# A change to a kernel

A Trainium2 kernel in raw Bass. Each change is traced through the code before it is run; then its result is given, and at the end why.

## The inputs

From the reference program:

~~~python
D_MODEL = 1024
BATCH = 1
SEQ = 512
DEPTH = 1
CHUNK = 64
D_MIX = D_MODEL
HEAD_DIM = 64
ATT_WIDTH = 3 * D_MIX // 8
ATT_HEADS = ATT_WIDTH // HEAD_DIM
ATT_PAST_CHUNKS = 8
ATT_BAND = (ATT_PAST_CHUNKS + 1) * CHUNK
REL_CLIP = 128
ML_WIDTH = 3 * D_MIX // 8
ML_HEADS = ML_WIDTH // HEAD_DIM
CONV_WIDTH = 4
GLA_WIDTH = D_MIX - ATT_WIDTH - ML_WIDTH
GLA_HEADS = 4
GLA_DV = GLA_WIDTH // GLA_HEADS
GLA_DK = GLA_DV // 2
GLA_KW = GLA_HEADS * GLA_DK
GLA_RANK = 16
GLA_TAU = 16.0
IN_SPLITS = (ATT_WIDTH, ATT_WIDTH, ATT_WIDTH, ATT_WIDTH,
             ML_WIDTH, ML_WIDTH, ML_WIDTH, ML_WIDTH, ML_HEADS, ML_HEADS, ML_WIDTH,
             GLA_KW, GLA_KW, GLA_WIDTH, GLA_RANK, GLA_WIDTH)
D_IN = sum(IN_SPLITS)
EPS = 1e-6
NEG = -1e30
DEPTH_2 = 2
MEM_LEN = 256
N_MIXERS = 3
N_MIX_HEADS = 12
MIX_WIDTH = N_MIX_HEADS * HEAD_DIM
N_MEM_HEADS = 4
MEM_WIDTH = N_MEM_HEADS * HEAD_DIM
OUT_WIDTH = MIX_WIDTH + MEM_WIDTH
Q_BLOCK = 128
MLA_Q_RANK = 256
MLA_KV_RANK = 128
def setup_inputs(seed=0):
    out = dict(first_inputs(seed))
    for name, value in second_inputs(seed + 1).items():
        if name != "x":
            out[name + "_2"] = value
    return out
def setup_inputs(seed=0):
    import zlib
    import numpy as np
    out = dict(_drawn_inputs(seed))
    spreads = {}
    factors = {'b_alpha': 3.353,
     'rel_bias': 8.0,
     'mem_norm_2': 8.0,
     'mem_q_gain_2': 8.0,
     'mem_k_gain_2': 8.0,
     'fox_q_gain_2': 3.997,
     'fox_k_gain_2': 4.813,
     'mla_qa_norm_2': 8.0,
     'mla_kva_norm_2': 5.508,
     'mla_q_gain_2': 8.0,
     'mla_k_gain_2': 8.0,
     'ffn_conv_b_2': 5.606}
    for name, (base, spread) in spreads.items():
        noise = np.random.default_rng([zlib.crc32(name.encode()), seed]).standard_normal(out[name].shape)
        drawn = base * np.exp(spread * noise) if base else spread * noise
        out[name] = jnp.asarray(drawn.astype(out[name].dtype))
    for name, factor in factors.items():
        out[name] = (out[name] * factor).astype(out[name].dtype)
    return out
~~~

## The kernel

This version passes the check below. Parts that the changes do not touch are left out, as marked.

~~~python
import itertools
from contextlib import ExitStack, contextmanager
import numpy as np
import concourse.bass as bass
from concourse import mybir
F32 = mybir.dt.float32
F32R = mybir.dt.float32r
BF16 = mybir.dt.bfloat16
I32 = mybir.dt.int32
ALU = mybir.AluOpType
ACT = mybir.ActivationFunctionType
AX = mybir.AxisListType.X
MUL, ADD, SUB, MAX, MIN = ALU.mult, ALU.add, ALU.subtract, ALU.max, ALU.min
P = 128
# ... lines 15 to 68 left out
OFFSET = {}
_at = 0
for _key, _c in CHUNKS.items():
# ... lines 72 to 81 left out
class Signal:
    def __init__(self, K, sem):
        self.K, self.sem, self.n = K, sem, 0
    def up(self, *names, frees=(), by=1):
        self.n += by
        for name in names:
            assert self.K.counting or self.K.value[name] == (self, self.n), name
            self.K.value[name] = (self, self.n)
        for name in frees:
            self.K.freed.setdefault(name, {})[id(self)] = (self, self.n)
        return self.sem, by
    def last(self):
        return self, self.n
class Waits:
    def __init__(self, e, K):
        self.e, self.K, self.seen = e, K, {}
    def wait_ge(self, signal, value):
        if value > self.seen.get(id(signal), 0):
            self.seen[id(signal)] = value
            self.e.wait_ge(signal.sem, value)
class Ring:
    def __init__(self, K, buffers, place=None):
        self.K, self.buffers, self.place, self.n = K, buffers, {} if place is None else place, 0
        K.rings.append(self)
# ... lines 106 to 111 left out
    def take(self, q, name):
        b = self.buffers[self.n % len(self.buffers)]
        self.n += 1
        self.place[name] = b
        return b.take(q, name)
    def __getitem__(self, name):
        return self.place.get(name, self.buffers[0]).t
class Buffer:
    def __init__(self, K, t, after=()):
        self.K, self.t, self.after, self.holder = K, t, after, None
    def take(self, q, name):
        if self.holder is not None:
            for signal, value in self.K.freed.get(self.holder, {}).values():
                q.wait_ge(signal, value)
            assert self.K.counting or self.holder in self.K.freed, (self.holder, name)
        else:
            for event in self.after:
                q.wait_ge(*self.K.at(event))
        self.holder = name
        return self.t
class Counted:
    def then_inc(self, sem, by):
        return self
class Counting:
    ins = Counted()
    def wait_ge(self, sem, value):
        pass
# ... lines 139 to 144 left out
    def at(self, name):
        if self.counting:
            return self.value.get(name, (self.pe, 0))
        return self.value[name]
    def bank(self, name):
        return self.in_bank.get(name, self.RA.buffers[0]).t
# ... lines 151 to 173 left out
def sp_load(e, q, K):
# ... lines 175 to 178 left out
    src = K.d["wts"][OFFSET[key]:OFFSET[key] + P * w].rearrange("(p w) -> p w", p=P)
    if i >= 3:
        q.wait_ge(*K.at(("wlo", i - 3)))
    e.dma_start(K.stage[i % 3][:, 0:w], src).then_inc(*K.wts_in[i % 3].up(("staged", i), by=16))
# ... lines 183 to 205 left out
        K.nhi, K.hi_at = (i + 1, 0) if last else (i, p.stop)
# ... lines 207 to 214 left out
        K.nlo, K.lo_at = (i + 1, 0) if last else (i, p.stop)
# ... lines 216 to 219 left out
class Parts:
    def __init__(self, gen, hi, lo, base=0):
        self.gen, self.hi, self.lo, self.base = gen, hi, lo, base
def pe_fm(e, q, K, key, x, kt, n, ring=None, rows=P, name=None, mid=None):
    i, hi, lo = K.chunk(q, *key)
    o = (ring or K.RA).take(q, name or key)[0:rows, 0:n]
    for k in range(kt):
        q.wait_ge(*K.at((x.gen, "hi", k)))
        q.wait_ge(*K.at((x.gen, "lo", k)))
# ... lines 229 to 232 left out
def pe_tm(e, q, K, key, g, x, tiles, cols, mid=None):
    outs = []
    i, hi, lo = K.chunk(q, key, g, 0)
    for c in range(tiles):
        outs.append(K.RA.take(q, (key, g, "c", c))[:, 0:cols])
        for k in range(4):
            q.wait_ge(*K.at((x.gen, "hi", k)))
            q.wait_ge(*K.at((x.gen, "lo", k)))
# ... lines 241 to 247 left out
    for c in range(tiles):
        for k in range(4):
            q.wait_ge(*K.at((x.gen, "hi", k + 4)))
            q.wait_ge(*K.at((x.gen, "lo", k + 4)))
# ... lines 252 to 255 left out
def pe_tiles(e, q, K, key, g, x, tiles, cols, extra=None, soon=False):
    two = [K.chunk(q, key, g, half) for half in range(2)]
    def products(c, half):
# ... lines 259 to 262 left out
        for k in range(4 * half, 4 * half + 4):
            q.wait_ge(*K.at((x.gen, "hi", k)))
            q.wait_ge(*K.at((x.gen, "lo", k)))
# ... lines 266 to 279 left out
def pe_turn(e, q, K, name, src, tiles, ring=None):
    b = (ring or K.RA).take(q, name)
    for c in range(tiles):
        z = e.transpose(b[:, c * P:(c + 1) * P], src(c), K.ident[:])
    z.then_inc(*K.pe.up(name))
def act_hi(e, q, K, name, bank, hi, scale=None):
# ... lines 286 to 291 left out
def dve_lo(e, q, K, name, bank, made, lo, hi, scale=None):
# ... lines 293 to 299 left out
def act_rstd(e, q, K, name, o, i, n, frees=()):
    e.activation(o, i, ACT.Ln, scale=1.0 / n, bias=K.epsc[0:i.shape[0], 0:1]).then_inc(*K.act.up((name, "ln"), frees=frees))
    q.wait_ge(*K.at((name, "ln")))
    e.activation(o, o, ACT.Exp, scale=-0.5).then_inc(*K.act.up(name))
def act_token_squares(e, q, K, name, src, tiles, at, loaded):
    for c in range(tiles):
        for hf in range(2):
            t = K.tmp.take(q, (name, "junk", c, hf))
            q.wait_ge(*K.at((loaded, c)))
            e.activation(t[:], src[:, c, hf * 512:(hf + 1) * 512], ACT.Square,
# ... lines 310 to 323 left out
    def mset(name, ap, v, after=None):
# ... lines 325 to 355 left out
def sp_init(e, q, K):
# ... lines 357 to 364 left out
    for hh in range(6):
        src = K.d["rel_ext"][hh:hh + 1, 1:513]
        skew = bass.AP(tensor=src.tensor, offset=src.offset, ap=[[1, P], [1, 512]])
# ... lines 368 to 474 left out
def act_sigmoid_ln(e, q, K, name, t, src, made):
    q.wait_ge(*K.at(made))
    e.activation(t, src, ACT.Exp, scale=-1.0).then_inc(*K.act.up((name, "exp")))
    q.wait_ge(*K.at((name, "exp")))
    e.activation(t, t, ACT.Ln, bias=1.0).then_inc(*K.act.up((name, "ln")))
def act_sigmoid(e, q, K, name, t, src, made):
    act_sigmoid_ln(e, q, K, name, t, src, made)
    q.wait_ge(*K.at((name, "ln")))
    e.activation(t, t, ACT.Exp, scale=-1.0).then_inc(*K.act.up((name, "sig")))
def act_den(e, q, K):
# ... lines 485 to 512 left out
    e.activation(K.gts[0:12, :], b[0:12, :], ACT.Identity, bias=K.bg[:, 0:1]).then_inc(*K.act.up("gts"))
# ... lines 514 to 524 left out
    for c in range(4):
        if c == 0:
            t = K.tmp.take(q, "al")
            q.wait_ge(*K.at("alrow"))
            e.activation(t[:], K.bank("alrow")[:], ACT.Identity, bias=K.col("b_alpha")).then_inc(
# ... lines 530 to 548 left out
    for c in range(4):
# ... lines 550 to 553 left out
        e.activation(K.G[:, c, :], K.G[:, c, :], ACT.Ln, bias=1.0).then_inc(*K.act.up(("mo", "ln", c)))
# ... lines 555 to 588 left out
def dve_den(e, q, K):
# ... lines 590 to 625 left out
    for c in range(4):
# ... lines 627 to 638 left out
        if c == 2:
            q.wait_ge(*K.at("aj"))
            e.tensor_tensor_scan(K.Am, ones6, K.aj[:], 0.0, MUL, MAX).then_inc(*K.dve.up("Am"))
# ... lines 642 to 727 left out
        q.wait_ge(*K.at(("gg", "silu", c)))
        q.wait_ge(*K.pool.last())
        e.tensor_tensor(K.gg[:, c, :], K.gg[:, c, :], K.ggn[:], MUL).then_inc(*K.pool.up(("gg", c)))
        yield
def pool_masks(e, q, K):
    q.wait_ge(*K.at(("att", "fin", 2)))
    q.wait_ge(*K.pool.last())
    for i, b in enumerate(K.kl.buffers + K.ql.buffers):
        q.wait_ge(*K.pool.last())
        e.memset(b.t[:], 0.0).then_inc(*K.pool.up("levels0" if i == 3 else ("levels0", i)))
    q.wait_ge(*K.pool.last())
    e.memset(K.msk[:], 0.0).then_inc(*K.pool.up("msk0"))
    for li in range(2, 7):
        s = 64 >> li
        nb = P // (2 * s)
        v4 = K.msk[:, li - 2, :].rearrange("p (a b s) -> p a b s", a=nb, b=2)[:, :, 1, :]
        q.wait_ge(*K.pool.last())
        e.memset(v4, 1.0).then_inc(*K.pool.up(("msk", li, 0)))
        q.wait_ge(*K.at(("msk", li, 0)))
        e.affine_select(out=v4, in_=v4, pattern=[[-2 * s, nb], [0, s]], compare_op=ALU.is_ge, fill=0.0, base=0,
                        channel_multiplier=1).then_inc(*K.pool.up(("msk", li, 1)))
        q.wait_ge(*K.at(("msk", li, 1)))
        e.affine_select(out=v4, in_=v4, pattern=[[2 * s, nb], [0, s]], compare_op=ALU.is_ge, fill=0.0, base=s - 1,
                        channel_multiplier=-1).then_inc(*K.pool.up(("msk", li)))
        if li > 3:
            pool_decay(e, q, K, DECAYS[li - 4])
        yield
def sp_again(e, q, K):
    x = K.d["x"].rearrange("a (c p) n -> p (a c) n", p=P)
    mem = K.d["mem_2"].rearrange("a (c p) n -> p (a c) n", p=P)
    q.wait_ge(*K.at(("ml", "y", 5)))
    e.dma_start(K.fgr[:], K.d["final_g"].rearrange("(a n) -> a n", a=1).to_broadcast([P, D])).then_inc(
        *K.late_in.up("fgr", by=16))
    yield
    q.wait_ge(*K.at(("gl", "B", LEVELS[-1], 3)))
    for c in range(4):
        e.dma_start(K.xt[:, c, :], x[:, c, :]).then_inc(*K.again_in.up(*["x2_in"] * (c == 3), by=16))
    q.wait_ge(*K.at(("gl", "O", 3)))
    for c in range(2):
        e.dma_start(K.memt[:, c, :], mem[:, c, :]).then_inc(*K.mem_in[c].up(("mem_in", c), by=16))
    yield
class Head:
    def __init__(self, q, k, v, width, ready, v_ready, causal=False, bias=None, prep=None, low=None, add=None,
                 paired=False, tri=None, factor=None):
        self.q, self.k, self.v, self.width, self.ready, self.v_ready = q, k, v, width, ready, v_ready
# ... lines 773 to 779 stand in the diff
        self.out_bank = out_bank
        self.items = []
        for h in range(0, len(heads), 2):
            order = [(i, s) for i in range(4) for s in range(2)] if heads[h].paired else [(i, s) for s in range(2) for i in range(4)]
            self.items += [(h + s, i) for i, s in order]
        if given:
            assert sorted(given) == sorted(self.items)
            self.items = given
        self.first = {h: min(t for t, item in enumerate(self.items) if item[0] == h) for h in range(len(heads))}
        self.begin = {min(self.first[h], self.first[h + 1]): h // 2 for h in range(0, len(heads), 2)}
        self.last = [max(t for t, item in enumerate(self.items) if item[0] // 2 == p) for p in range(len(heads) // 2)]
        self.given, self.pta = given, pta
        self.steps = range(-2, len(self.items) + 8)
    def n(self, t):
# ... lines 794 to 802 stand in the diff
                return self.heads[h].prep, "qk"[t - t0 + 4]
        return None
    def done(self, t):
        return self.last.index(t) if t in self.last else None
    def turned_on_act(self, t):
        return self.st is not None or (self.pta is not None and self.items[t][0] < 4)
    def post(self, t):
        return self.done(t - 7) if self.gen else None
# ... lines 811 to 817 stand in the diff
                q.wait_ge(*K.at(r))
            z[t] = e.matmul(b[:, 0:n], H.q(i), H.k(n), start=True, stop=not (H.causal or H.low or H.add or H.tri))
        for t, i, H, n, b in at:
            if H.low:
                e.matmul(b[:, 0:n], H.q(i), H.low(i, n)[1], start=False, stop=False)
        for t, i, H, n, b in at:
            if H.low:
                z[t] = e.matmul(b[:, 0:n], H.low(i, n)[0], H.k(n), start=False, stop=not (H.causal or H.add or H.tri))
        for t, i, H, n, b in at:
            if H.add:
                e.matmul(b[:, 0:n], *H.add(n), start=False, stop=False)
            if H.causal:
                q.wait_ge(*K.at("maskb"))
                z[t] = e.matmul(b[:, n - P:n], K.identb[:], K.maskb[:], start=False, stop=True)
        for part in range(2):
            for t, i, H, n, b in at:
                if H.tri:
                    o = n - P + 64 * part
                    z[t] = e.matmul(b[:, o:o + 64], *H.tri(part), start=False, stop=part == 1)
        for t, i, H, n, b in at:
            z[t].then_inc(*K.pe.up((A.name, "S", t), frees=H.prep(None) if H.prep and i == 3 else ()))
    def turn(t):
        n = A.n(t)
        b = A.T.take(q, (A.name, "T", t))
        q.wait_ge(*K.at((A.name, "P", t)))
        for j in range(n // P):
            z = e.transpose(b[:, j * P:(j + 1) * P], A.P[A.name, "P", t][:, j * P:(j + 1) * P], K.ident[:])
        z.then_inc(*K.pe.up((A.name, "T", t), frees=[(A.name, "P", t)]))
    def pv(t):
        h, i = A.items[t]
        n = A.n(t)
        if t in A.begin:
            A.O.go_on_at(A.out_bank(h // 2))
            A.O.take(q, (A.name, "O", h // 2))
        at = ((h % 2) * 4 + i) * 64
        o = K.bank((A.name, "O", h // 2))[:, at:at + 64]
        q.wait_ge(*K.at((A.name, "pt", t)))
        for j in range(n // P):
            for r in A.heads[h].v_ready(j):
                q.wait_ge(*K.at(r))
            z = e.matmul(o, A.pt[A.name, "pt", t][:, j * P:(j + 1) * P], A.heads[h].v(j), start=j == 0, stop=j == n // P - 1)
        z.then_inc(*K.pe.up((A.name, "pv", t), frees=[(A.name, "pt", t)]))
# ... lines 860 to 866 stand in the diff
            pv(t - 5)
        p = A.post(t)
        if p is not None:
            q.wait_ge(*K.at((A.name, "fin", p)))
            b = A.T.take(q, (A.name, "yT", p))
            for c in range(4):
                z = e.transpose(b[:, c * P:(c + 1) * P], A.y[A.name, "y", p][:, c, :], K.ident[:])
            z.then_inc(*K.pe.up((A.name, "yT", p), frees=[(A.name, "y", p)]))
        if A.prep(t):
            prep, which = A.prep(t)
            name, src, nz = prep(which)
            b = A.R.take(q, (name, "T"))
            for r in nz:
                q.wait_ge(*K.at(r))
            for c in range(4):
                z = e.transpose(b[0:96, c * P:(c + 1) * P], src(c), K.ident[:])
            z.then_inc(*K.pe.up((name, "T")))
        if late:
            score(A.scored(t))
        yield
def act_att(e, q, K, A):
    N = len(A.items)
    def soft(t):
# ... lines 890 to 896 stand in the diff
            m = A.mx[:, h, i:i + 1]
            q.wait_ge(*K.at(made))
            q.wait_ge(*K.at((A.name, "mx0", t)))
            e.activation(m, m, ACT.Identity, scale=factor).then_inc(*K.act.up((A.name, "mx", t)))
# ... lines 901 to 907 stand in the diff
        if 3 <= t <= N + 2 and A.turned_on_act(t - 3):
            n = A.n(t - 3)
            o = (A.pt if A.pta is None else A.pta).take(q, (A.name, "pt", t - 3))
            act_evac(e, q, K, (A.name, "pt", t - 3), (A.name, "T", t - 3), o[:, 0:n], K.bank((A.name, "T", t - 3))[:, 0:n])
        if A.prep(t):
            prep, which = A.prep(t)
            name, scale, r = prep(which + "h")
            hi = K.mring[which].take(q, name)
            for x in r:
                q.wait_ge(*K.at(x))
            q.wait_ge(*K.at((name, "T")))
            e.activation(hi[0][:], K.bank((name, "T"))[0:96, :], ACT.Identity, scale=scale).then_inc(*K.act.up((name, "hi")))
        p = A.post(t)
        if p is not None:
            kt = (p + 6) % 8
            act_hi(e, q, K, (A.gen, "hi", kt), (A.name, "yT", p), K.hhi[:, kt, :])
        yield
def dve_att(e, q, K, A):
    N = len(A.items)
    def soft(t):
        h, i = A.items[t]
        n, m = A.n(t), A.mx[:, h, i:i + 1]
        if A.heads[h].bias:
            s = A.st.take(q, (A.name, "s", t))
            q.wait_ge(*K.at("U"))
            q.wait_ge(*K.at((A.name, "S", t)))
            e.tensor_tensor_reduce(s[:, 0:n], K.bank((A.name, "S", t))[:, 0:n], A.heads[h].bias(n), 1.0, -3e38, ADD, MAX,
                                   m).then_inc(*K.dve.up((A.name, "mx0", t), frees=[(A.name, "S", t)]))
# ... lines 936 to 943 stand in the diff
        rr = A.rs[:, 2 * p:2 * p + 2, :]
        if tiles[0] == 0:
            q.wait_ge(*K.at((A.name, "pv", A.last[p])))
            e.reciprocal(rr, rr).then_inc(*K.dve.up((A.name, "rr", p)))
            if A.y is not None:
                A.y.take(q, (A.name, "y", p))
            q.wait_ge(*K.at((A.name, "rr", p)))
        for i in tiles:
            ov = b[:, :].rearrange("p (h i n) -> p h i n", h=2, i=4)[:, :, i, :]
            e.tensor_tensor(A.out(p, i), ov, rr[:, :, i:i + 1].to_broadcast([P, 2, 64]), MUL).then_inc(
                *K.dve.up((A.name, "fin", p) if i == 3 else (A.name, "fin", p, i), frees=[(A.name, "O", p)] * (i == 3)))
    late = 0 if A.st is not None else 1
    for t in A.steps:
        if late <= t < N + late:
            soft(t - late)
        p = A.post(t - 1)
        if p is not None:
            kt = (p + 6) % 8
            dve_lo(e, q, K, (A.gen, "lo", kt), (A.name, "yT", p), (A.gen, "hi", kt), K.hlo[:, kt, :], K.hhi[:, kt, :])
        if 3 <= t <= N + 2 and not A.turned_on_act(t - 3):
            n = A.n(t - 3)
            o = A.pt.take(q, (A.name, "pt", t - 3))
            dve_evac(e, q, K, (A.name, "pt", t - 3), (A.name, "T", t - 3), o[:, 0:n], K.bank((A.name, "T", t - 3))[:, 0:n])
        if A.prep(t - 1):
            prep, which = A.prep(t - 1)
            name, scale, r = prep(which + "h")
            hi, lo = K.mring[which][name]
            q.wait_ge(*K.at((name, "hi")))
            e.scalar_tensor_tensor(out=lo[:], in0=K.bank((name, "T"))[0:96, :], scalar=scale, in1=hi[:].bitcast(F32),
                                   op0=MUL, op1=SUB).then_inc(*K.dve.up((name, "lo"), frees=[(name, "T")]))
        for wait, tiles in ((6, (2, 3)), (5, (0, 1))):
            if A.done(t - wait) is not None:
                finish(A.done(t - wait), tiles)
        yield
def att_heads(K):
    def head(h):
        hf, m = half(h), h // 2
        def bias(n):
            base = K.U[:, h, n - 1:n]
            return bass.AP(tensor=base.tensor, offset=base.offset, ap=[base.ap[0], [-1, n]])
        return Head(lambda i: K.aqh[hf, m, i * P:(i + 1) * P], lambda n: K.akh[hf, m, 0:n],
                    lambda j: K.av[:, j, h * 64:(h + 1) * 64], lambda i: P * (i + 1),
                    [("aqh", m), ("aql", m), ("akh", m), ("akl", m)], lambda j: [("av", j)], bias=bias,
                    low=lambda i, n: (K.aql[hf, m, i * P:(i + 1) * P], K.akl[hf, m, 0:n]), paired=True)
    return [head(h) for h in range(6)]
def act_log_sigmoid(e, q, K, name, src, rows):
    t = K.tmp.take(q, (name, "ls"))[0:rows, :]
    q.wait_ge(*K.at((name, "pre")))
    e.activation(t, src, ACT.Abs).then_inc(*K.act.up((name, "abs")))
# ... lines 993 to 995 left out
    e.activation(t, t, ACT.Ln, bias=1.0).then_inc(*K.act.up((name, "ln")))
def dve_log_sigmoid(e, q, K, name, src, rows):
    q.wait_ge(*K.at((name, "ln")))
    e.scalar_tensor_tensor(out=src, in0=src, scalar=0.0, in1=K.tmp[name, "ls"][0:rows, :], op0=MIN, op1=SUB).then_inc(
# ... lines 1000 to 1007 left out
def pe_ml(e, q, K):
    for u in range(ML_STEPS):
# ... lines 1010 to 1015 left out
        at = [(h, J, K.RS1.take(q, ("ml", "S", h, J))) for h, J in ml_pair(u)]
        for h, J, b in at:
# ... lines 1018 to 1020 left out
            e.matmul(b[:, 0:n], K.cqk[half(h), 3 + h // 2, J * P:(J + 1) * P], K.cqk[half(h), h // 2, J * P:T],
                     start=True, stop=True).then_inc(*K.pe.up(("ml", "S", h, J)))
# ... lines 1023 to 1037 left out
def act_ml(e, q, K):
    for u in range(ML_STEPS):
        for h, J in ml_pair(u):
# ... lines 1041 to 1045 left out
            e.activation(t[:, 0:n], K.bank(("ml", "A", h))[:, J * P:T], ACT.Exp, scale=-1.0,
                         bias=K.acol[:, J, h:h + 1]).then_inc(
# ... lines 1048 to 1062 left out
def dve_ml(e, q, K):
    for u in range(ML_STEPS):
        for h, J in ml_pair(u):
# ... lines 1066 to 1069 left out
            q.wait_ge(*K.at(("ml", "S", h, J)))
            q.wait_ge(*K.at(("ml", "d", h, J)))
            e.scalar_tensor_tensor(out=K.scs["ml", "s", h][:, OFF[J]:OFF[J] + n], in0=K.bank(("ml", "S", h, J))[:, 0:n],
                                   scalar=0.125, in1=K.dts["ml", "d", h, J][:, 0:n], op0=MUL, op1=MUL).then_inc(
                *K.dve.up(("ml", "s", h, J), frees=[("ml", "S", h, J), ("ml", "d", h, J)]))
        for h in range(6):
            if u == ml_out(h):
# ... lines 1077 to 1079 left out
                e.tensor_tensor(den.unsqueeze(2), den.unsqueeze(2), K.ecol[:, :, h:h + 1], MAX).then_inc(
# ... lines 1081 to 1086 left out
            if u == ml_out(h) + 1:
                q.wait_ge(*K.at(("ml", "q", h)))
                e.tensor_reduce(K.small[:, 32 + 4 * h:36 + 4 * h],
                                K.tmp["ml", "q", h][:, 0:256].rearrange("p (i n) -> p i n", i=4),
                                AX, ADD).then_inc(*K.dve.up(("ml", "qsum", h), frees=[("ml", "q", h)]))
# ... lines 1092 to 1115 left out
def dve_level(e, q, K, li):
# ... lines 1117 to 1128 left out
    else:
        J = li - 8
# ... lines 1131 to 1142 left out
def act_level(e, q, K, li):
# ... lines 1144 to 1151 left out
    else:
        J = li - 8
        q.wait_ge(*K.at(("gl", "nref", li)))
        e.activation(t[:, 0:P], K.bT[:, J * P:(J + 1) * P], ACT.Exp, scale=-1.0,
                     bias=K.bT[:, J * P + 127:J * P + 128]).then_inc(*K.act.up(("gl", "e0", li)))
        e.activation(t[:, P:T - J * P], K.bT[:, (J + 1) * P:T], ACT.Exp, bias=K.nref[:, J:J + 1]).then_inc(
# ... lines 1158 to 1166 left out
def pe_gla(e, q, K):
# ... lines 1168 to 1208 left out
    for i in range(4):
        b = K.RG.take(q, ("gl", "O", i))
        for h in range(4):
            o = b[:, h * 64:(h + 1) * 64]
            for J in range(i):
                q.wait_ge(*K.at(("gl", "AX", J, h)))
# ... lines 1215 to 1227 left out
    at = slice(32 * a, 32 * a + 32)
    return K.ATT[at, :, :, at], K.ATD[at]
def act_gla(e, q, K):
    for at_i, li in enumerate(LEVELS):
        if li >= 8:
            n = (11 - li) * P
            q.wait_ge(*K.at(("ml", "y", 5)))
            for h in (0, 2):
                act_evac(e, q, K, ("gl", "AX", li - 8, h), ("gl", "B", li, h), K.AXT[li - 8][:, h, :], K.bank(("gl", "B", li, h))[:, 0:n])
# ... lines 1237 to 1259 left out
def dve_masks(e, q, K):
    for li in (7, 2, 3, 4, 5, 6):
        if li < 7:
            q.wait_ge(*K.at(("msk", li)))
        src = K.msk[:, li - 2, :] if li < 7 else K.ident[:]
        e.tensor_reduce(K.cut[:, li - 2, :], src.rearrange("p (a n) -> p n a", a=4), AX, ADD).then_inc(*K.dve.up(("cut", li)))
# ... lines 1266 to 1273 left out
def dve_gla(e, q, K):
    for at_i, li in enumerate(LEVELS):
        for h in range(4):
            b = K.bank(("gl", "B", li, h))
            if li >= 8:
                n = (11 - li) * P
                q.wait_ge(*K.at(("ml", "y", 5)))
                if h % 2:
                    dve_evac(e, q, K, ("gl", "AX", li - 8, h), ("gl", "B", li, h), K.AXT[li - 8][:, h, :], b[:, 0:n])
# ... lines 1283 to 1314 left out
    for i in range(4):
# ... lines 1316 to 1318 left out
        e.tensor_reduce(K.small[:, 64 + 4 * i:68 + 4 * i], K.tmp["gl", "sq", i][:, 0:256].rearrange("p (h n) -> p h n", h=4),
                        AX, ADD).then_inc(*K.dve.up(("gl", "sum", i), frees=[("gl", "sq", i)]))
# ... lines 1321 to 1375 left out
def act_wo1(e, q, K):
# ... lines 1377 to 1387 left out
    for n, (gi, c) in enumerate(ITEMS):
# ... lines 1389 to 1391 left out
        if gi == 0 and c == 2:
            act_token_squares(e, q, K, "mem", K.memt, 2, 160, "mem_in")
            q.wait_ge(*K.at(("mem", "sum")))
# ... lines 1395 to 1421 left out
def dve_wo1(e, q, K):
# ... lines 1423 to 1431 left out
    for n, (gi, c) in enumerate(ITEMS):
# ... lines 1433 to 1439 left out
        if gi == 0 and c == 2:
            dve_token_sums(e, q, K, "mem", 2, 160)
# ... lines 1442 to 1456 left out
    r, rs = K.small[:, 136:140], K.small[:, 140:144]
    q.wait_ge(*K.at(("wo1", "w", 2, 3, "sum")))
    e.tensor_reduce(K.small[:, 128:136].rearrange("p (c v) -> p c v", c=4), K.sqs, AX, ADD).then_inc(*K.dve.up(("wo1", "sums")))
    q.wait_ge(*K.at(("wo1", "r")))
    e.tensor_tensor(rs, K.small[:, 129:136:2], r, MUL).then_inc(*K.dve.up(("wo1", "sums1")))
    q.wait_ge(*K.at(("wo1", "sums1")))
    e.tensor_tensor(rs, rs, r, MUL).then_inc(*K.dve.up(("wo1", "sums2")))
    q.wait_ge(*K.at(("wo1", "s")))
    e.tensor_tensor(rs, rs, r, MUL).then_inc(*K.dve.up(("wo1", "rs")))
    yield
    q.wait_ge(*K.at(("wo1", "rs")))
# ... lines 1468 to 1483 left out
def act_square(e, q, K, s, k, parts=None):
# ... lines 1485 to 1513 left out
    name, at = GAINS[s]
    e.activation(K.xu[0][:, m, :], K.xT[:, m, :], ACT.Identity, scale=K.col(name, at + m)).then_inc(*K.act.up((("u", s), "hi", m)))
def dve_scaled(e, q, K, s, m):
    name, at = GAINS[s]
# ... lines 1518 to 1520 left out
def pe_norm(e, q, K, s):
    x = Parts(("u", s), *K.xu)
    K.RA.go_on_at(0)
    for n, key in enumerate(PAIRS[s]):
        i, hi, lo = K.chunk(q, *key)
        o = K.RA.take(q, key)
        for k in range(8):
            q.wait_ge(*K.at((x.gen, "hi", k)))
            q.wait_ge(*K.at((x.gen, "lo", k)))
# ... lines 1530 to 1534 left out
def act_norm(e, q, K, s, gen):
# ... lines 1536 to 1538 left out
    for k in range(8):
        if k == 4:
            yield
        q.wait_ge(*K.at((gen, "n", k)))
        e.copy(K.hhi[:, k, :], K.tmpd[gen, k][:]).then_inc(*K.act.up((gen, "hi", k)))
    yield
def dve_norm(e, q, K, s, gen):
    def low(k):
        q.wait_ge(*K.at((gen, "hi", k)))
        e.tensor_tensor(K.hlo[:, k, :], K.tmpd[gen, k][:], K.hhi[:, k, :].bitcast(F32), SUB).then_inc(
            *K.dve.up((gen, "lo", k), frees=[(gen, k)]))
    gname, g0 = GAINS[s]
    for k in range(8):
        if k == 4:
            yield
        t = K.tmpd.take(q, (gen, k))
        q.wait_ge(*K.at(("rb", s)))
        e.scalar_tensor_tensor(out=t[:], in0=K.xT[:, k, :], scalar=K.col(gname, g0 + k), in1=K.hold["rb", s][:], op0=MUL,
                               op1=MUL).then_inc(*K.dve.up((gen, "n", k)))
# ... lines 1558 to 1573 left out
    at = FV[g][0] - 1536
    n = min(FV[g][1], 768 - at)
    return K.fv[:, c, at:at + n], n
def pe_fox(e, q, K):
    x = Parts("h2", K.hhi, K.hlo)
    def values(g, c, part, chunk):
# ... lines 1580 to 1582 left out
        for k in range(k0, k0 + kt):
            q.wait_ge(*K.at((x.gen, "hi", k)))
            q.wait_ge(*K.at((x.gen, "lo", k)))
# ... lines 1586 to 1638 left out
def act_fox(e, q, K):
# ... lines 1640 to 1664 left out
    for g in range(2):
        if g:
            q.wait_ge(*K.at("ffT"))
            e.activation(K.fpre[:], K.bank("ffT")[0:12, :], ACT.Identity, bias=K.fb[:, 0:1]).then_inc(
# ... lines 1669 to 1747 left out
                    base=-1, channel_multiplier=1).then_inc(*K.pool.up("below1"))
    q.wait_ge(*K.pool.last())
    e.memset(K.below[0:1, 0:64], 1.0).then_inc(*K.pool.up("below2"))
    q.wait_ge(*K.pool.last())
    e.memset(K.below[64:65, 64:128], 1.0).then_inc(*K.pool.up("below"))
    q.wait_ge(*K.pool.last())
    e.memset(K.later[:], NEG).then_inc(*K.pool.up("later0"))
    q.wait_ge(*K.pool.last())
    e.affine_select(out=K.later[:], in_=K.later[:], pattern=[[1, P]], compare_op=ALU.is_ge, fill=0.0, base=0,
                    channel_multiplier=-1).then_inc(*K.pool.up("later"))
def pool_fox(e, q, K):
    def low(j):
        hi, lo, g = fox_out(K, j)
        if lo is not None:
            q.wait_ge(*K.at(("fh", j)))
            q.wait_ge(*K.pool.last())
            e.tensor_tensor(lo, K.tmp["fr", j][:], hi.bitcast(F32), SUB).then_inc(*K.pool.up(("fl", j), frees=[("fr", j)]))
    yield
    q.wait_ge(*K.pool.last())
    e.memset(K.cb[:].bitcast(F32), 0.0).then_inc(*K.pool.up("cb0"))
    pool_tri(e, q, K)
    pool_part(e, q, K, K.sq0, ("fsq", 0))
    yield
    for j in range(1, 14):
        pool_part(e, q, K, K.sq0, ("fsq", j))
        low(j - 1)
        yield
    low(13)
    yield
def mem_heads(K, l, mqT):
    def head(h):
        return Head(lambda i: mqT[half(h), h // 2, i * P:(i + 1) * P], lambda n: K.kmg[half(h), h // 2, :],
                    lambda j: K.vmem[:, j, h * 64:(h + 1) * 64], lambda i: 256,
                    [("mqT" if l == 0 else "mqT1", h // 2), ("kmg", l)], lambda j: [("vmem", j)], paired=True)
    return [head(h) for h in range(4)]
def fox_heads(K):
    def head(h):
        hf, m = half(h), h // 2
        return Head(lambda i: K.fqh[hf, m, i * P:(i + 1) * P], lambda n: K.fkh[hf, m, 0:n],
                    lambda j: K.fv[:, j, h * 64:(h + 1) * 64], lambda i: P * (i + 1),
                    [("fh", 2 + m), ("fl", 2 + m), ("fh", 8 + m), ("fl", 8 + m), ("cb", 96), "selr", "later"],
                    lambda j: [("fv", j, g) for g in range(1 + (h < 6))],
                    low=lambda i, n: (K.fql[hf, m, i * P:(i + 1) * P], K.fkl[hf, m, 0:n]),
                    add=lambda n: (K.selr[hf, h:h + 1].to_broadcast([64, P]), K.cb[hf, 0:n]), paired=True,
                    tri=lambda part: (K.below[hf, 64 * (h % 2) + 64 - 64 * part:64 * (h % 2) + 192 - 64 * part],
# ... lines 1793 to 1803 stand in the diff
LATE = 5
def pe_out(e, q, K, l):
    x = Parts(f"o{l}", K.hhi, K.hlo)
    s = 1 + 2 * l
    early = [k for k in range(8) if k != LATE]
    def begin(m):
        return (m, *K.chunk(q, f"wo{l}", m), K.RA.take(q, (f"wo{l}", m)))
    def products(tile, ks, first=False, last=False):
        m, i, hi, lo, b = tile
        for k in ks:
            q.wait_ge(*K.at((x.gen, "hi", k)))
            q.wait_ge(*K.at((x.gen, "lo", k)))
            z = mm3(e, b[:], hi[:, k, :], lo[:, k, :], x.hi[:, k, :], x.lo[:, k, :], first and k == ks[0], last and k == ks[-1])
        if last:
            z.then_inc(*K.pe.up((f"wo{l}", m), K.used(i)))
    def sums(m):
        if m == 0:
            K.STAT.take(q, ("stat", s))
        pe_sum_parts(e, q, K, K.sqo[l], ("sq", s, m), K.bank(("stat", s))[:], K.onesr, m == 0, False, ("sum", s, m))
    K.RA.go_on_at(0)
    t0 = begin(0)
    products(t0, early, first=True)
    yield
    t1 = begin(1)
    products(t1, early[0:4], first=True)
    products(t0, [LATE], last=True)
    products(t1, early[4:] + [LATE], last=True)
    yield
    for m in range(2, 8):
        t = begin(m)
        products(t, range(4), first=True)
        if m == 2:
            sums(0)
        products(t, range(4, 8), last=True)
        sums(m - 1)
        yield
def out_steps():
    return [()] + [(0, 1)] + [(m,) for m in range(2, 8)]
def act_out(e, q, K, l):
    for ms in out_steps():
        for m in ms:
            act_square(e, q, K, 1 + 2 * l, m, K.sqo[l])
            act_scaled(e, q, K, 1 + 2 * l, m)
        yield
# ... lines 1848 to 1866 left out
    up, down, (ahi, alo, cr) = f"up{l}", f"down{l}", K.ff[l]
# ... lines 1868 to 1899 left out
def act_ffn(e, q, K, l):
    up, down, (ahi, alo, cr) = f"up{l}", f"down{l}", K.ff[l]
    def conv(key, ch):
# ... lines 1903 to 1905 left out
        e.activation(t[:], divided(K, 1 + 2 * l, key) if first else K.bank(key)[:], ACT.Identity, scale=K.col(f"cw{l}", 3 * ch + 2), bias=K.col(f"cb{l}", ch)).then_inc(
# ... lines 1907 to 1951 left out
    up, down, (ahi, alo, cr) = f"up{l}", f"down{l}", K.ff[l]
# ... lines 1953 to 1993 left out
    up, down, (ahi, alo, cr) = f"up{l}", f"down{l}", K.ff[l]
# ... lines 1995 to 2053 left out
def dve_rope(e, q, K):
# ... lines 2055 to 2067 left out
    for w, (quarter, shift) in enumerate(((0.0, 0.0), (0.25, float(np.pi / 2)))):
# ... lines 2069 to 2083 left out
        e.tensor_scalar(r, r, -lim, None, MAX).then_inc(*done((w, 7)))
# ... lines 2085 to 2262 left out
def dve_group(e, q, K, j):
    qt, kt = K.grp[j]
    rq, rk = K.r16[:, 2 * j, :], K.r16[:, 2 * j + 1, :]
    def sums(name, r, c):
        q.wait_ge(*K.at((name, j, c, "sq")))
        e.tensor_reduce(r[:, 4 * c:4 * c + 4], K.tsq[name, j, c, "sq"][:, 0:384].rearrange("p (h n) -> p h n", h=4), AX,
# ... lines 2269 to 2348 left out
    at = [((i + 0.5) / n, k, name) for k, (name, n) in enumerate(parts) for i in range(n)]
# ... lines 2350 to 2397 left out
def run(e, q, K, signal, stages, ahead=None, behind=None):
    begun = {}
    for g, name in enumerate(SCHEDULE):
        K.step = g
# ... lines 2402 to 2416 left out
    for name, stage in begun.items():
# ... lines 2418 to 2420 left out
    K.nchunk = 0
# ... lines 2422 to 2432 left out
    K.nhi = K.hi_at = 0
# ... lines 2434 to 2445 left out
    K.nlo = K.lo_at = 0
# ... lines 2447 to 2469 left out
    K.nload = 0
# ... lines 2471 to 2476 left out
def memory(nc, K, ctx):
    def sb(name, shape, dt=F32, scope=ctx):
        return scope.enter_context(nc.sbuf_tensor(name, shape, dt))
# ... lines 2480 to 2491 left out
    K.in_bank = {}
    K.RA, K.STAT = Ring(K, banks[0:7], K.in_bank), Ring(K, banks[7:8], K.in_bank)
    K.RS, K.RT, K.RO = (Ring(K, b, K.in_bank) for b in (banks[0:4], banks[4:6], banks[6:8]))
    K.RS1, K.RT1, K.RO1 = (Ring(K, b, K.in_bank) for b in (banks[0:3], banks[3:5], banks[5:6]))
    K.RS2, K.RT2, K.RO2, K.RO0 = (Ring(K, b, K.in_bank) for b in (banks[0:2], banks[2:4], banks[4:6], banks[4:5]))
    K.RG, K.RP = (Ring(K, b, K.in_bank) for b in (banks[0:6], banks[6:8]))
    K.RQ, K.RH, K.RS3 = (Ring(K, b, K.in_bank) for b in (banks[2:4], [banks[3], banks[7]], banks[0:3]))
    K.ident, K.identb, K.maskb = sb("ident", [P, P]), sb("identb", [P, P], BF16), sb("maskb", [P, P], BF16)
    K.zerob = sb("zerob", [P, P], BF16)
    K.ones, K.blk = sb("ones", [P, P]), sb("blk", [P, P])
    K.onesr, K.blkr = sb("onesr", [P, P], F32R), sb("blkr", [P, P], F32R)
    K.epsc, K.vc, K.small = sb("epsc", [P, 1]), sb("vc", [P, NVEC]), sb("small", [P, 256])
    K.sqs = K.small[:, 96:128].rearrange("p (c v g) -> p c v g", c=4, v=2)
    K.fb, K.sinT, K.cosT = sb("fb", [12, 1]), sb("sinT", [P, 4, 16]), sb("cosT", [P, 4, 16])
    K.gs, K.gs1, K.gq96 = sb("gs", [P, 4]), sb("gs1", [P, 1]), sb("gq96", [96, 2])
    ctx.enter_context(nc.sbuf_tensor("phase", [P, 96], F32, align_bytes=512))
    K.stage = [sb(f"wstage{i}", [P, CAP]) for i in range(3)]
    K.whi = [sb(f"whi{i}", [P, CAP], F32R) for i in range(3)]
    K.wlo = [sb(f"wlo{i}", [P, CAP], F32R) for i in range(3)]
    with ExitStack() as s:
        K.hhi, K.hlo = sb("hhi", [P, 8, T], F32R, s), sb("hlo", [P, 8, T], F32R, s)
# ... lines 2513 to 2517 left out
    K.xT = sb("xT", [P, 8, T])
    K.tmp = ring("tmp", 5, [P, T])
    K.tmpd = Ring(K, [Buffer(K, b.t) for b in K.tmp.buffers[3:5]])
    K.hold = ring("hold", 1, [P, T])
    K.kmn, K.kmg, K.vmem = sb("kmn", [P, 2, 256]), sb("kmg", [P, 2, 256]), sb("vmem", [P, 2, 256])
    K.yt = K.xT[:].rearrange("p a b -> p (a b)").rearrange("p (c n) -> p c n", c=4)
    K.fr = K.hold.buffers[0].t[0:6, :]
    K.Fsum = K.em = K.kmg[0:6].rearrange("p a b -> p (a b)")
    with above(0) as s:
        K.bT, K.gts, K.aj = sb("bT", [P, T], scope=s), sb("gts", [70, T], scope=s), sb("aj", [6, T], scope=s)
        K.Am = K.gts[64:70, :]
        K.gml, K.ggn, K.wal = sb("gml", [P, 384], scope=s), sb("ggn", [P, 256], scope=s), sb("wal", [48, P], scope=s)
        K.bg, K.acol, K.ecol = sb("bg", [12, 1], scope=s), sb("acol", [P, 4, 6], scope=s), sb("ecol", [P, 4, 6], scope=s)
        K.mden, K.nref = sb("mden", [P, 6, 4], scope=s), sb("nref", [P, 3], scope=s)
        mx, rs = sb("att_mx", [P, 6, 4], scope=s), sb("att_rs", [P, 6, 4], scope=s)
    with above(10240) as s:
        K.mva, K.cqk, K.G = sb("mva", [P, 4, 6, 65], scope=s), sb("cqk", [P, 6, T], scope=s), sb("G", [P, 4, 384], scope=s)
    with above(10240) as s:
        K.mh, K.ml = sb("mh", [P, 8, 256], F32R, s), sb("ml", [P, 8, 256], F32R, s)
        K.memt = sb("memt", [P, 2, D], scope=s)
    with above(10240) as s:
        K.ATT, K.gg = sb("ATT", [P, 4, 4, P], scope=s), sb("gg", [P, 4, 256], scope=s)
        K.AXT = [sb(f"AX{J}", [P, 4, (3 - J) * P], scope=s) for J in range(3)]
    with above(35328) as s:
        K.aqh, K.aql, K.akh, K.akl = (sb(n, [P, 3, T], F32R, s) for n in ("aqh", "aql", "akh", "akl"))
        K.av, K.U = sb("av", [P, 4, 384], scope=s), sb("U", [P, 6, 512], scope=s)
        K.att = Attention("att", att_heads(K), (K.RS2, K.RT2, K.RO2, None, K.RS2), ring("att_P", 3, [P, T], s), ring("att_pt", 3, [P, T], s),
                          ring("att_s", 2, [P, T], s), mx, rs,
                          lambda p, i: K.yt[:, i, p * P:(p + 1) * P].rearrange("p (h n) -> p h n", h=2))
    with above(35328) as s:
        K.dts, K.scs, K.hm = ring("dt", 3, [P, T], s), ring("scm", 4, [P, 1280], s), sb("hm", [P, 4, 6, 64], scope=s)
        K.kl, K.ql, K.lt = ring("kl", 2, [P, T], s, ["levels0"]), ring("ql", 2, [P, T], s, ["levels0"]), ring("lt", 3, [P, T], s)
        K.gq, K.gk, K.gv = sb("gq", [P, T], scope=s), sb("gk", [P, T], scope=s), sb("gv", [P, 4, 256], scope=s)
        K.msk, K.cut = sb("msk", [P, 5, P], scope=s), sb("cut", [P, 6, 32], scope=s)
        K.ATD = K.msk[:, 0:4, :].rearrange("p c (h n) -> p c h n", h=4)
    with above(35328) as s:
        K.lt8 = Ring(K, ring("lt8", 3, [P, T], s, [("ml", "y", 5)]).buffers, K.lt.place)
    for n in (47616, 64000):
        with above(n) as s:
            K.lt.buffers += ring(f"lt{n}", 2, [P, T], s, [("ml", "y", 5)]).buffers
    with above(2048) as s:
        K.fgr = sb("fgr", [P, D], scope=s)
    with above(35328) as s:
        K.yh, K.yl = sb("yh", [P, 8, T], F32R, s), sb("yl", [P, 8, T], F32R, s)
        K.xt = sb("xt", [P, 4, D], scope=s)
    with above(35328) as s:
        K.u, K.x1 = sb("u", [P, 4, D], scope=s), sb("x1", [P, 4, D], scope=s)
    with above(90624) as s:
        K.hg = sb("hg", [P, 4, 4, 64], scope=s)
    with ExitStack() as s:
        K.fqh, K.fql, K.fkh, K.fkl = (sb(n, [P, 6, T], F32R, s) for n in ("fqh", "fql", "fkh", "fkl"))
        K.fv, late = sb("fv", [P, 4, 768], scope=s), ("x1T", 7)
        y = ring("y0_", 2, [P, 4, P], s, [late])
        pt = ring("fox_pt", 1, [P, T], s, [late])
        K.ffr = sb("ffr", [P, 128], scope=s)[:, 0:48].rearrange("p (c n) -> p c n", c=4)
        K.mqT, K.cum, K.fpre = sb("mqT", [P, 2, T], scope=s), sb("cum", [12, T], scope=s), sb("fpre", [12, T], scope=s)
        K.cb, K.selr = sb("cb", [P, T], F32R, s), sb("selr", [P, 16], F32R, s)[:, 0:12]
        K.below, K.later = sb("below", [P, 256], BF16, s), sb("later", [P, P], BF16, s)
        sb("fill2", [P, 48], scope=s)
        with ExitStack() as s2:
            K.sq0 = pairs("sq0", 2, [P, T], s2)
        with ExitStack() as s2:
            with ExitStack() as s3:
                pt.buffers += ring("fox_pt1", 2, [P, T], s3, [("fs", 13)]).buffers
                K.foxatt = Attention("fox", mem_heads(K, 0, K.mqT) + fox_heads(K), (K.RS, K.RT, K.RO, None, K.RS), K.tmp, pt, None, sb("fox_mx", [P, 16, 4], scope=s3),
# ... lines 2583 to 2589 stand in the diff
        K.xu = tuple(sb(f"x{p}", [P, 8, T], F32R, s) for p in "hl")
    with above(58880) as s:
        K.xd = sb("xd", [P, 2, T], scope=s)
    def feed_forward(l):
        with ExitStack() as s:
            ahi, alo = sb(f"ahi{l}", [P, 11, T], F32R, s), sb(f"alo{l}", [P, 11, T], F32R, s)
            cr = ring(f"cr{l}_", 4, [P, T], s)
            if l == 0:
                K.posi, K.posf, K.ivf = sb("posi", [P, 4], I32, s), sb("posf", [P, 4], scope=s), sb("ivf", [P, 16], scope=s)
                K.ang, K.kk, K.rr = sb("ang", [P, 4, 16], scope=s), sb("kk", [P, 4, 16], scope=s), sb("rr", [P, 2, 4, 16], scope=s)
                K.sqf = pairs("sqf", 1, [P, T], s)
            else:
                K.ob = [Buffer(K, sb(f"ob{i}", [P, 4, P], scope=s)) for i in range(2)]
                K.ob_ring = Ring(K, K.ob)
            return ahi, alo, cr
    K.ff = [feed_forward(0)]
    with ExitStack() as s:
        K.grp = [(queries0, keys0)] + [tuple(sb(f"{n}t{i}", [P, 4, 4, 96], scope=s) for n in "qk") for i in (1, 2)]
        K.vts = [sb(f"vt{i}", [P, 4, 4, 64], scope=s) for i in range(3)]
        K.mqT1 = sb("mqT1", [P, 2, T], scope=s)
        K.lhi, K.llo = sb("lhi", [P, 3, T], F32R, s), sb("llo", [P, 3, T], F32R, s)
        K.krr, K.krt = sb("krr", [P, 4, 32], scope=s), sb("krt", [P, 4, 4, 16], scope=s)
        held = K.hold.buffers[0].t
        K.r4 = [K.krt[:]] + [held[:, o:o + 256].rearrange("p (c h n) -> p c h n", c=4, h=4) for o in (0, 256)]
        K.r4 += [sb("r43", [P, 4, 4, 16], scope=s)[:]]
        K.r16 = sb("r16", [P, 6, 16], scope=s)
        K.mring = {n: pairs(f"m{n}", 2, [96, T], s) for n in "qk"}
        y1 = ring("y1_", 2, [P, 4, P], s)
        with ExitStack() as s2:
            K.tmpl = ring("tmpl", 2, [P, T], s2)
            K.tsq = Ring(K, [Buffer(K, b.t, [("llo", 2), "krT"]) for b in K.tmpl.buffers])
            pt = ring("mla_pt", 3, [P, T], s2)
            K.mlaatt = Attention("mla", mem_heads(K, 1, K.mqT1) + mla_heads(K), (K.RS2, K.RT, K.RO, K.RQ, K.RS3), K.tmp, pt, None, sb("mla_mx", [P, 16, 4], scope=s2),
                                 sb("mla_rs", [P, 16, 4], scope=s2),
                                 lambda p, i: y1["mla", "y", p][:, i, :].rearrange("p (h n) -> p h n", h=2), "o1", y1,
                                 out_bank=lambda p: 0 if p < 2 else (p + 1) % 2)
    K.ff.append(feed_forward(1))
def build(nc, d, out):
    K = Kernel()
    K.d, K.out = d, out
    K.rings, K.value, K.freed, K.order, K.first_step, K.last_step = [], {}, {}, [], [], {}
    with ExitStack() as ctx:
        def signal(name):
            return Signal(K, ctx.enter_context(nc.semaphore(name)))
        K.pe, K.act, K.dve, K.pool = (signal(n) for n in ("product", "scalar_made", "vector_made", "pool_made"))
        K.wts_in = [signal(f"staged{i}") for i in range(3)]
        K.consts_in, K.bias_in, K.gates_in = signal("consts_in"), signal("bias_in"), signal("gates_in")
        K.again_in, K.late_in = signal("again_in"), signal("late_in")
        K.x_in, K.mem_in = [signal(f"x_in{c}") for c in range(4)], [signal(f"mem_in{c}") for c in range(2)]
        K.stored = [signal("stored0"), signal("stored1")]
        signals = [K.pe, K.act, K.dve, K.pool, K.consts_in, K.bias_in, K.gates_in, K.again_in, K.late_in, *K.wts_in, *K.x_in, *K.mem_in, *K.stored]
        memory(nc, K, ctx)
        def start():
            for s in signals:
                s.n = 0
            for r in K.rings:
                r.start()
        K.counting = True
# ... lines 2648 to 2650 left out
        K.counting = False
# ... lines 2652 to 2667 left out
def lay_out(inputs):
    a = {k: np.asarray(v) for k, v in inputs.items()}
# ... lines 2670 to 2700 left out
    return {k: np.ascontiguousarray(v) for k, v in out.items()}
def kernel(**inputs):
# ... lines 2703 to 2706 left out
    d = {k: nc.dram_tensor(f"in_{k}", v.shape, mybir.dt.from_np(v.dtype), kind="ExternalInput").ap()
         for k, v in arrays.items()}
    out = nc.dram_tensor("out_0", (1, T, D), F32, kind="ExternalOutput").ap()
    build(nc, d, out)
    r = run_bass_kernel_spmd(nc, [{f"in_{k}": v for k, v in arrays.items()}], core_ids=[0])
    return r.results[0]["out_0"]
~~~

## The check

Each version is built for the chip and then run in the instruction-level simulator with its race detector on. The run must end, and the outputs must be finite and agree with the reference within bounds. A version can fail by a data race, a semaphore race, a deadlock, NaN or inf, wrong values, a read of memory that it has not written, or a refusal by the build. The simulator fills memory that was never written with NaN and refuses most reads of bytes that still belong to an earlier tile.

## Change 1, to the kernel above

~~~diff
--- before.py
+++ after.py
@@ -773,7 +773,8 @@
         self.causal, self.bias, self.prep, self.low, self.add, self.paired = causal, bias, prep, low, add, paired
         self.tri, self.factor = tri, factor
 class Attention:
-    def __init__(self, name, heads, rings, P, pt, st, mx, rs, out, gen=None, y=None, given=None, pta=None, out_bank=lambda p: p % 2):
+    def __init__(self, name, heads, rings, P, pt, st, mx, rs, out, gen=None, y=None, given=None, pta=None, out_bank=lambda p: p % 2, joined=()):
+        self.joined = joined
         self.name, self.heads, self.pt, self.st, self.mx, self.rs = name, heads, pt, st, mx, rs
         self.out, self.gen, self.y, self.P = out, gen, y, P
         self.S, self.T, self.O, self.R, self.S4 = rings
@@ -794,9 +795,21 @@
         h, i = self.items[t]
         return self.heads[h].width(i)
     def scored(self, t):
+        if self.items[t] in self.joined:
+            return []
         if self.heads[self.items[t][0]].paired:
-            return [t, t + 1] if self.items[t][0] % 2 == 0 else []
+            if self.items[t][0] % 2:
+                return []
+            return [t, t + 1] + [t + 2, t + 3] * self.shared(t)
         return [t]
+    def shared(self, t):
+        return t + 2 < len(self.items) and self.items[t + 2] in self.joined
+    def lead(self, t):
+        return t - 2 if self.items[t] in self.joined else t
+    def scores(self, K, t):
+        a = self.lead(t)
+        o = self.n(a) if a < t else 0
+        return K.bank((self.name, "S", a))[:, o:o + self.n(t)]
     def prep(self, t):
         for h, t0 in self.first.items():
             if self.heads[h].prep is not None and t - t0 in (-4, -3):
@@ -811,7 +824,10 @@
 def pe_att(e, q, K, A):
     N = len(A.items)
     def score(ts):
-        at = [(t, A.items[t][1], A.heads[A.items[t][0]], A.n(t), (A.S4 if A.items[t][0] < 4 else A.S).take(q, (A.name, "S", t))) for t in ts]
+        for t in ts:
+            if A.lead(t) == t:
+                (A.S4 if A.items[t][0] < 4 else A.S).take(q, (A.name, "S", t))
+        at = [(t, A.items[t][1], A.heads[A.items[t][0]], A.n(t), A.scores(K, t)) for t in ts]
         z = {}
         for t, i, H, n, b in at:
             for r in H.ready:
@@ -860,7 +876,8 @@
     for t in A.steps:
         late = 0 <= t < N and A.R is not None and A.items[t][0] >= 4
         if 0 <= t < N and A.scored(t) and not late:
-            score(A.scored(t))
+            for k in range(0, len(A.scored(t)), 2):
+                score(A.scored(t)[k:k + 2])
         if 3 <= t <= N + 2:
             turn(t - 3)
         if 5 <= t <= N + 4:
@@ -890,7 +907,7 @@
         h, i = A.items[t]
         n = A.n(t)
         p = A.P.take(q, (A.name, "P", t))
-        src = A.st[A.name, "s", t] if A.heads[h].bias else K.bank((A.name, "S", t))
+        src = A.st[A.name, "s", t] if A.heads[h].bias else A.scores(K, t)
         factor = 1.0
         if A.heads[h].factor:
             factor, made = A.heads[h].factor(i)
@@ -901,7 +918,7 @@
         q.wait_ge(*K.at((A.name, "mx", t)))
         e.activation(p[:, 0:n], src[:, 0:n], ACT.Exp, bias=A.mx[:, h, i:i + 1], scale=factor,
                      accum_out=A.rs[:, h, i:i + 1]).then_inc(
-            *K.act.up((A.name, "P", t), frees=[(A.name, "s" if A.heads[h].bias else "S", t)]))
+            *K.act.up((A.name, "P", t), frees=[(A.name, "s", t) if A.heads[h].bias else (A.name, "S", A.lead(t))] * (not A.shared(t))))
     for t in A.steps:
         if 1 <= t <= N:
             soft(t - 1)
@@ -936,8 +953,10 @@
             q.wait_ge(*K.at((A.name, "mx0", t)))
             e.tensor_scalar(m, m, -1.0, None, MUL).then_inc(*K.dve.up((A.name, "mx", t)))
         else:
-            q.wait_ge(*K.at((A.name, "S", t)))
-            e.tensor_reduce(m, K.bank((A.name, "S", t))[:, 0:n], AX, MAX, negate=True).then_inc(
+            q.wait_ge(*K.at((A.name, "S", t + 2 if A.shared(t) else t)))
+            if A.lead(t) < t:
+                q.wait_ge(*K.at((A.name, "P", A.lead(t))))
+            e.tensor_reduce(m, A.scores(K, t), AX, MAX, negate=True).then_inc(
                 *K.dve.up((A.name, "mx0" if A.heads[h].factor else "mx", t)))
     def finish(p, tiles):
         b = K.bank((A.name, "O", p))
@@ -1793,11 +1812,11 @@
                                       K.later[hf, hf]))
     return [head(h) for h in range(12)]
 def fox_order():
-    mem = [[(h + s, i) for s in range(2)] for h in (0, 2) for i in range(4)]
+    mem = [[(h + s, i + k) for k in range(2) for s in range(2)] for h in (0, 2) for i in (0, 2)]
     out = []
     for h in range(4, 16, 2):
         for i in range(4):
-            if i == 0 or (i == 2 and h < 8):
+            if i == 0 and h < 12:
                 out += mem.pop(0)
             out += [(h, i), (h + 1, i)]
     return out
@@ -2583,7 +2602,8 @@
                                      sb("fox_rs", [P, 16, 4], scope=s3),
                                      lambda p, i: y["fox", "y", p][:, i, :].rearrange("p (h n) -> p h n", h=2), "o0", y, fox_order(),
                                      Ring(K, ring("fox_pta", 3, [P, 256], s3, [("fs", 13)]).buffers, pt.place),
-                                     lambda p: 0 if p < 2 else 1)
+                                     lambda p: 0 if p < 2 or p == 6 else 1,
+                                     {(h, i) for h in range(4) for i in (1, 3)} | {(h, 1) for h in range(4, 16)})
     with above(0) as s:
         K.sqo = [pairs(f"sq2{l}", 1, [P, T], s, [(n, "pv", 63), (n, "fin", 7)]) for l, n in enumerate(("fox", "mla"))]
     with above(58880) as s:
~~~

### Trace

1. Hunks in order.
 - `__init__` gains `joined`.
 - `scored` returns up to four items; `shared`, `lead` and `scores` are new. A joined item lies in the score bank of item t-2, at column offset n(t-2).
 - `score` takes a bank only for leads.
 - `pe_att` calls `score` two items at a time.
 - ACT `soft` reads `A.scores(K, t)`, and `frees` changes.
 - DVE `soft` waits on S of t+2 for a shared item, and on P of the lead for a joined one.
 - `fox_order` regroups the memory heads in fours.
 - The fox `Attention` gets a new `out_bank` and the `joined` set.

2. Item order by hand. `mem` has four groups, each `[(h,i),(h+1,i),(h,i+1),(h+1,i+1)]`, popped at h = 4, 6, 8, 10 when i is 0. That gives 0-3 memory pair 0; 4-11 heads 4,5; 12-15 pair 0; 16-23 heads 6,7; 24-27 memory pair 1; 28-35 heads 8,9; 36-39 pair 1; 40-47, 48-55, 56-63 the rest. There are 16 + 48 = 64 items, each once, so `assert sorted(given) == sorted(self.items)` holds and four pops match four groups.

3. Does t-2 always name the right lead? Item 2 is (0,1), lead 0 is (0,0). Item 6 is (4,1), lead 4 is (4,0). Item 14 is (0,3), lead 12 is (0,2). Item 63 has no t+2 because `t + 2 < len(self.items)` is false. False sharing: item 2 has (4,0) at t+2, item 10 has (0,2) and item 6 has (4,2), none joined. `scored(0)` is [0,1,2,3], `scored(1)` to `scored(3)` are empty, `scored(4)` is [4..7], `scored(8)` is [8,9]. Every item is scored once.

4. Columns. Memory: 256 + 256 = 512 fp32, exactly the 2 KiB bank. Fox: 128 for i=0, then 256 at offset 128, ending at 384. `b` is now the item's own slice, so `b[:, 0:n]` and `o = n - P + 64 * part` stay relative: the tri writes of (4,1) land at 256..383 of the bank. In bounds.

5. Does the joined item's `start=True` destroy the lead? The Trainium skill's PSUM page says that a first matmul clears the bits, not the data, over the bank and quadrants. The danger is an accumulation still open there. `score(A.scored(t)[k:k + 2])` issues every matmul of the leads, low, add and tri included, before the second call begins, and TensorE completes matmuls in program order. The lead's sum is finished; only its bits go, and nothing adds to it again. Within one call the two interleaved groups sit in different banks.

6. Can DVE read bank 0 while PE still writes item 2 there? DVE waits `(A.name, "S", t + 2 if A.shared(t) else t)`. S(2) is incremented by `z[2]`, item 2's last matmul: the memory group's only one, or tri part 1 for fox. After it PE only writes item 3 in the other bank. S(2) also counts above S(0) on the same signal, so the lead's data is covered. ACT reads item t only after mx(t), which DVE produces behind that wait.

7. Can ACT and DVE read one bank together, which that page calls a collision? ACT exp of lead 0 follows mx(0), when DVE's reduce of item 0 is complete. DVE's reduce of item 2 waits `(A.name, "P", A.lead(t))`, the exp's completion. ACT's exp of 2 waits mx(2). All four reads are in a chain. Items 0 and 1 lie in different banks. Closed.

8. Freeing. For a shared lead, `* (not A.shared(t))` gives an empty list; for the joined item it frees `(A.name, "S", A.lead(t))`, the holder name that `take` recorded. The next taker therefore waits for P(2), behind every read of both halves. For (h,2) and (h,3), lead(t) is t, freed as before. With a bias, `("s", t)` is still freed, since nothing is joined there.

9. Deadlock over the four score banks. Step 0 takes banks 0,1; step 4 banks 2,3; step 8 banks 0,1, needing P(2), P(3), which ACT makes at steps 3, 4. Step 10 takes 2,3, needing P(6), P(7), ACT steps 7, 8; mx(7) is DVE step 8 and needs S(7) from PE step 4 and P(5) from ACT step 6. Step 12 needs P(8), P(9), ACT steps 9, 10. Middle: step 46 needs P(43), ACT step 44. End: 22 double takes make 44, so items 60,61 use banks 0,1 and 62,63 use 2,3. Every bank wait points at an earlier step. DVE's new wait for a joined item t looks at ACT step t-1 from DVE step t+1, and that exp needs only DVE step t-1. No cycle.

10. Does a run of four memory items overrun the three `fox_pta` buffers? pt(3) at ACT step 6 needs pv(0), PE step 5, which needs pt(0), ACT step 3. Later, pt(15) at ACT step 18 reuses item 12's buffer and needs pv(12), PE step 17. PE step 17 needs turn(14), hence P(14), ACT step 15. At step 18 PE also places yT of pair 2: its T bank was T(14)'s, freed by pt(14) at ACT step 17. turn(16) at step 19 needs pt(15) and turn(17) at step 20 needs DVE's `lo` at step 19, whose soft(18) needs S(18) from PE step 16. All earlier.

11. Output banks. `RO` entry 0 holds pair 0 (items 0-15), pair 1 (24-39), pair 6 (48-55). Entry 1 holds pairs 2 (4-11), 3 (16-23), 4 (28-35), 5 (40-47), 7 (56-63). No overlap. Tightest: pair 3 begins with pv(16) at PE step 21, and pair 2's fin is DVE step 17; pair 4 at step 33 against fin at 29; pair 5 at step 45 against fin at 41. Pair 6 begins at step 53 against pair 1's fin at 45. `O.take` waits for each fin in any case.

12. The y ring of two: pairs finish in order 2, 0, 3, 4, 1, 5, 6, 7, taken at last+5 and freed at last+7, with the closest gap being 11 to 15. Two buffers suffice. Pair 7 is still last, so kt = 5 still matches `LATE`, and bank 7, shared with `STAT`, still ends with pair 7. Bank 6 now ends with pair 6, freed by its fin before `RA` reuses it.

13. The other users, `att` and `mla`, have `joined` empty: `shared` is False, `lead(t)` is t, `scores` is the old `[:, 0:n]`, and `[t + 2, t + 3] * False` adds nothing. The unsplit late call to `score` therefore sees the same lists as before.

14. Weighing. The riskiest new access is DVE's reduce of a joined item in the bank ACT is exponentiating; `q.wait_ge(*K.at((A.name, "P", A.lead(t))))` closes it, and the t+2 wait closes PE against DVE. SCHEDULE is left out, but the step count and the final bank holders that matter to it are kept or freed. No fault was found; the forecast is a pass.

Verdict before the run: it passes the check (chance of passing: 90 in 100).

### Result

The version passed the check. It also gave the right result on a Trainium2 chip.

## Why change 1 passed

A near version failed with a data race:

~~~text
PsumBankConflict: PSUM bank conflict (core 0): DVE READ(bank0) and the earlier PE WRITE(bank0) both use PSUM bank 0, partitions 0-31, and nothing orders them: the earlier instruction is PE instruction #2857 and engine DVE is only synchronized with PE instructions through #2855.
Prior Instruction I-3202 :  PE Matmult out=[dt.float32@bank0_set+256:[[512, 128], [1, 256]]] in=[dt.float32@kmg_set:[[512, 64], [1, 256]], dt.float32@mqT_set+128:[[1024, 64], [1, 128]]] start_tensor_calc=True stop_tensor_calc=True tile_size=(64, 128) tile_position=(0, 0)  update:S[product]++1
[cut]
~~~

From that version to this one:

~~~diff
--- before.py
+++ after.py
@@ -877,5 +877,6 @@
         late = 0 <= t < N and A.R is not None and A.items[t][0] >= 4
         if 0 <= t < N and A.scored(t) and not late:
-            score(A.scored(t))
+            for k in range(0, len(A.scored(t)), 2):
+                score(A.scored(t)[k:k + 2])
         if 3 <= t <= N + 2:
             turn(t - 3)
@@ -953,5 +954,5 @@
             e.tensor_scalar(m, m, -1.0, None, MUL).then_inc(*K.dve.up((A.name, "mx", t)))
         else:
-            q.wait_ge(*K.at((A.name, "S", t)))
+            q.wait_ge(*K.at((A.name, "S", t + 2 if A.shared(t) else t)))
             if A.lead(t) < t:
                 q.wait_ge(*K.at((A.name, "P", A.lead(t))))
~~~

The weakest spot is a score bank that now holds two items: DVE may reduce the lead while PE still fills the joined half. `q.wait_ge(*K.at((A.name, "S", t + 2 if A.shared(t) else t)))` closes it. S(t+2) is incremented on the joined item's last matmul, and PE writes nothing more there until P of the joined item frees the bank. For a joined item, the wait on P of its lead keeps DVE off the bank while ACT reads it.

The near version waited only for S(t). Its message gives a PE write at `bank0_set+256`, 256 columns wide, from `kmg_set` and `mqT_set+128`: item (0,1) in the second half of the lead's bank. DVE was synchronized through #2855, and the write is #2857. That fits four one-matmul scores with S(0) at #2855 and S(2) at #2857; the reader is likely the reduce of item 0, since the message does not name it.

The rule that the bank counts, not the columns, comes from the message and the Trainium skill's PSUM page.

The split into `score(A.scored(t)[k:k + 2])` guards something else. By that page, the joined item's `start=True` would clear the bits of a lead whose `low` and `add` products are still to come. No run shows that alone (not run).

The trace in hindsight. Step 6 decided it, with steps 5 and 7 beside it; the near run confirms the hazard of step 6.

Step 8 is false at "For (h,2) and (h,3), lead(t) is t, freed as before": for h < 4, (h,3) is joined with lead t-2 and (h,2) frees nothing itself, as step 3's item 14 with lead 12 shows. The words hold for h of 4 and up.

Step 9 is false at "that exp needs only DVE step t-1": `A.P.take` also waits for an earlier P buffer, which PE's `turn` frees.

Step 10 rested on left-out lines for what the evacuations and `dve_lo` free, and step 14 left SCHEDULE open. The pass settles these for the simulator, and the chip run gave the right result.

To carry over. When two score tiles are packed into one PSUM bank, check that the first reader waits for the last write to the whole bank, that readers on different engines are chained, and that the first tile's accumulation ends before the second's start clears the bits.
